# A change to a kernel

A Trainium2 kernel in raw Bass. Each change is traced through the code before it is run; then its result is given, and at the end why.

## The inputs

From the reference program:

~~~python
D_MODEL = 1024
BATCH = 1
SEQ = 256
DEPTH = 1
MIX_WIDTH = D_MODEL
CONV_WIDTH = MIX_WIDTH // 2
FFT_WIDTH = MIX_WIDTH - CONV_WIDTH
GROUP_DIM = 64
CONV_HEADS = CONV_WIDTH // GROUP_DIM
FFT_GROUPS = FFT_WIDTH // GROUP_DIM
IN_PROJ_WIDTH = 3 * CONV_WIDTH + FFT_WIDTH
CONV_K = 3
MEM_LEN = 256
XATTN_HEADS = 4
XATTN_HEAD_DIM = D_MODEL // XATTN_HEADS
N_EXPERTS = 32
TOP_K = 4
D_EXPERT = D_MODEL
SWIGLU_LIMIT = 7.0
SWIGLU_ALPHA = 1.702
ROW_BLOCK = 128
EPS = 1e-5
DEPTH_2 = 4
N_MIXERS = 3
ROPE_THETA = 500000.0
EPS_2 = 1e-6
Q_BLOCK = 128
MASK_VALUE = -1e30
A_HEADS = 8
A_HEAD_DIM = D_MODEL // A_HEADS // 2
A_V_DIM = 2 * A_HEAD_DIM
A_ROT = A_HEAD_DIM // 4
B_HEADS = 16
B_Q_RANK = 384
B_KV_RANK = 256
B_NOPE = 64
B_ROPE = 32
B_V = 64
C_GROUPS = ((128, 1), (512, 4), (2048, 16))
C_HEADS = 16
C_HEAD_DIM = 64
C_ROT = C_HEAD_DIM // 4
C_BLOCK = 64
FFN_DIM = -(-8 * D_MODEL // (3 * 256)) * 256
N_A = (DEPTH_2 + 2) // 3
N_B = (DEPTH_2 + 1) // 3
N_C = DEPTH_2 // 3
def setup_inputs(seed=0):
    out = dict(first_inputs(seed))
    for name, value in second_inputs(seed + 1).items():
        if name != "x":
            out[name + "_2"] = value
    return out
def setup_inputs(seed=0):
    import zlib
    import numpy as np
    out = dict(_drawn_inputs(seed))
    spreads = {}
    factors = {'norm_xattn': 8.0,
     'b_gate_up': 3.304,
     'b_down': 2.682,
     'final_norm_2': 2.829,
     'a_lambda_q2_2': 3.265,
     'a_subln_2': 3.262,
     'b_q_norm_2': 8.0,
     'b_kv_norm_2': 8.0}
    for name, (base, spread) in spreads.items():
        noise = np.random.default_rng([zlib.crc32(name.encode()), seed]).standard_normal(out[name].shape)
        drawn = base * np.exp(spread * noise) if base else spread * noise
        out[name] = jnp.asarray(drawn.astype(out[name].dtype))
    for name, factor in factors.items():
        out[name] = (out[name] * factor).astype(out[name].dtype)
    return out
~~~

## The kernel

This version passes the check below. Parts that the changes do not touch are left out, as marked.

~~~python
import math
import numpy as np
import concourse.bass as bass
from concourse import mybir
from contextlib import ExitStack
F32 = mybir.dt.float32
F32R = mybir.dt.float32r
I32 = mybir.dt.int32
ALU = mybir.AluOpType
ACT = mybir.ActivationFunctionType
AX = mybir.AxisListType
D = 1024
S = 256
P = 128
KB = D // P
NT = S // P
# ... lines 17 to 20 left out
TOP = 4
CAP = 64
LEVELS = S // CAP
ITEMS = E + 16
FB = 22
EPS1, EPS2 = 1e-5, 1e-6
LIMIT, ALPHA = 7.0, 1.702
R = 4
SR = 2
UW = 2048
# ... lines 31 to 94 left out
PRE = {"w_in": 0, "w_k": 8, "w_v": 12, "w_out": 16, "w_q": 20, "w_o": 24}
N_PRE = 28
# ... lines 97 to 102 stand in the diff
    for _n in _names:
        POST[_n, _l] = _at
# ... lines 105 to 107 left out
N_POST = _at
def program(nc, x, mem, consts, dft, params, pre, post, router, bgu, bdown, wgu, wdn, out):
    ctx = ExitStack()
    with ctx:
        def sb(name, shape, dt=F32):
            return ctx.enter_context(nc.sbuf_tensor(name, shape, dt))
        def sem(name):
            return ctx.enter_context(nc.semaphore(name))
# ... lines 116 to 119 left out
        hid_hi = sb("hid_hi", [P, 4, S], F32R)
        hid_lo = sb("hid_lo", [P, 4, S], F32R)
        w_hi = sb("w_hi", [P, SR, UW], F32R)
        w_lo = sb("w_lo", [P, SR, UW], F32R)
# ... lines 124 to 128 left out
        prob = sb("prob", [P, 2, 1536])
        probt = sb("probt", [P, 1536])
        sq = prob[:, :, :].rearrange("p a n -> p (a n)")[:, 0:KB * S].rearrange("p (k n) -> p k n", n=S)
        root = sb("root", [P, S])
        rstd = sb("rstd", [P, S])
        eps1 = sb("eps1", [P, 1])
        eps2 = sb("eps2", [P, 1])
# ... lines 136 to 141 left out
        bank = [ctx.enter_context(nc.psum_tensor(f"bank{b}", [P, 512], F32)) for b in range(8)]
        def c(name):
            a, n = CONST[name]
            return con[:, a:a + n]
        def g(name, k=0):
            return par[:, PARAM[name] + k:PARAM[name] + k + 1]
        def blocks(a, w=S):
            return a.rearrange("p (b n) -> p b n", n=w)
        def f32(a):
            return a.bitcast(F32)
        def area(at, n):
            return big[:, at * 256:(at + n) * 256]
        ones, ident = c("ones"), c("ident")
# ... lines 155 to 161 left out
        post_done, post_hi, post_lo = sem("post_unit_done"), sem("post_unit_rounded"), sem("post_unit_split")
        s_nhi, s_nlo = sem("norm_rounded"), sem("norm_split")
        s_osp = sem("att_out_rounded")
        s_evac = sem("tile_evacuated")
# ... lines 166 to 170 left out
        s_tab = sem("rope_table_scaled")
        s_link = sem("dve_step")
        s_raw, s_rot = sem("rope_raw"), sem("rope_rotated")
        s_fpq, s_fpe, s_fy = sem("fft_seq_done"), sem("fft_seq_copied"), sem("fft_group_done")
        s_sc, s_max, s_exp, s_prob, s_tr, s_pt, s_pv, s_o = (sem("att_" + n) for n in ("scores", "max", "exp", "prob", "turned", "probt", "pv", "out"))
# ... lines 176 to 185 left out
        POST_PH = Phase(post_in, post_hi, post_lo, post_done, N_POST)
# ... lines 187 to 191 left out
        def split_act(act, ph, u, i=0, per=0):
            if u >= ph.n:
                return
            w = ph.cols(u)
            act.wait_ge(ph.arrived[u % R], 16 * (u // R + 1) + i * (16 * per // R))
            if u >= SR:
                act.wait_ge(ph.done, u - SR + 1 + i * per)
            act.activation(w_hi[:, u % SR, 0:w], ring[:, u % R, 0:w], ACT.Copy).then_inc(ph.hi, 1)
        def split_dve(dve, ph, u, i=0, per=0):
            if u >= ph.n:
                return
            w = ph.cols(u)
            dve.wait_ge(ph.hi, u + 1 + i * per)
            dve.tensor_tensor(w_lo[:, u % SR, 0:w], ring[:, u % R, 0:w], f32(w_hi[:, u % SR, 0:w]), ALU.subtract).then_inc(ph.lo, 1)
        def wait_unit(pe, ph, u, i=0, per=0):
            pe.wait_ge(ph.lo, u + 1 + i * per)
        def products(pe, out, w, x, k0, k1, start, stop, **kw):
            for k in range(k0, k1):
                (wh, wl), (xh, xl) = w(k), x(k)
                pe.matmul(out, wh, xh, start=start and k == k0, stop=False, **kw)
                pe.matmul(out, wh, xl, start=False, stop=False, **kw)
                mm = pe.matmul(out, wl, xh, start=False, stop=stop and k == k1 - 1, **kw)
            return mm
# ... lines 215 to 274 left out
                dve.scalar_tensor_tensor(out[k], a, g(m["gain"][0], m["gain"][1] + k), rstd[:, :], ALU.mult, ALU.mult).then_inc(s_norm, 1)
# ... lines 276 to 278 left out
                    dve.tensor_tensor(m["lo"][k], out[k], f32(m["dst"][k]), ALU.subtract).then_inc(s_nlo, 1)
# ... lines 280 to 285 left out
        link = Link()
        JOBS = {}
        tiles_so_far = [0]
        def add_tiles(name, n):
            JOBS[name] = tiles_so_far[0]
            tiles_so_far[0] += n
            return JOBS[name]
        def tile_bank(t):
            return bank[4 + t % 4]
        def tile_free(pe, t, i=0, per=0):
            if t >= 4:
                pe.wait_ge(s_evac, t - 3 + i * per)
# ... lines 298 to 324 left out
        def project(pe, ph, u, t, kind, src, kc=KB, i=0, per=0, tper=None, between=None):
# ... lines 326 to 364 left out
            def reduce(self, dve):
                dve.wait_ge(s_hsq, 4 * self.j + 4)
                if self.j:
                    dve.wait_ge(s_hsum, self.j)
                dve.tensor_reduce(ssq[:, :], sq.rearrange("p k n -> p n k"), AX.X, ALU.add).then_inc(s_hss, 1)
# ... lines 370 to 379 left out
            def root(self, act):
                act.wait_ge(s_hsum, self.j + 1)
                if self.j:
                    act.wait_ge(s_hrstd, self.j)
                act.activation(hroot[:, :], bank[0][:, 0:S + 4], ACT.Sqrt, bias=self.eps[:, 0:1], scale=1.0 / D).then_inc(s_hroot, 1)
            def rstd(self, dve, tiles):
                dve.wait_ge(s_hroot, self.j + 1)
                if tiles:
                    dve.wait_ge(s_evac, tiles)
                dve.reciprocal(hrstd[:, :], hroot[:, :]).then_inc(s_hrstd, 1)
                dve.wait_ge(s_hrstd, self.j + 1)
        rows = hrstd[:, 0:S]
        rows2 = rows.unsqueeze(1).to_broadcast([P, 2, S])
        def column(t_):
            return hrstd[:, S + 2 * t_:S + 2 * t_ + 1]
        def hand_stage(h):
            def act_(act):
                for i in range(4):
                    h.hi(act, i)
                for i in range(4):
                    h.square(act, i)
            def dve_(dve):
                for i in range(4):
                    h.lo(dve, i)
            stage(act=act_, dve=dve_)
        def tile_done(eng, ph, u, i=0, per=0):
            eng.wait_ge(ph.done, u + 1 + i * per)
        his = [ht[:, k, :] for k in range(KB)]
        los = [hl[:, k, :] for k in range(KB)]
        hts = list(zip(his, los))
# ... lines 410 to 422 left out
        memt = blocks(area(40, 8))
        raw = probt[:, 0:1024].rearrange("p (a n) -> p a n", a=2)
# ... lines 425 to 433 stand in the diff
            STAGES.append(dict(pe=pe, act=act, dve=dve, sp=sp))
        def loads(ph, dram, u0, n, width=UW):
            def run(sp):
                for u in range(u0, u0 + n):
                    if u >= R:
                        sp.wait_ge(ph.lo, u - R + 1)
                    sp.dma_start(ring[:, u % R, 0:width], dram[u, :, 0:width]).then_inc(ph.arrived[u % R], 16)
            return run
        def splits_act(ph, u0, n):
            def run(act):
                for u in range(u0, u0 + n):
                    split_act(act, ph, u + SR)
# ... lines 446 to 452 stand in the diff
                for i in range(n):
                    if hand is not None and i == 0:
                        project_first(pe, ph, u0, t0, kinds[0], src, hand)
                    else:
                        project(pe, ph, u0 + i, t0 + i, kinds[i], src, kc, between=hand.total if hand is not None and i == 1 else None)
            def act_(act):
                for i in range(n):
                    split_act(act, ph, u0 + i + SR)
                    if hand is not None and i == 0:
                        hand.root(act)
            def dve_(dve):
                if hand is not None:
                    hand.reduce(dve)
                for i in range(n):
                    split_dve(dve, ph, u0 + i + SR)
                    if hand is not None and i == 0:
# ... lines 469 to 492 stand in the diff
            def act_(act):
                for i in range(4):
# ... lines 495 to 501 left out
            def dve_(dve):
# ... lines 503 to 527 left out
        att_count = dict(sc=0, mx=0, exp=0, prob=0, tr=0, pt=0, pv=0, o=0)
        def attention(name, heads, groups, twins, q, k, v, pv_parts, o_dst, scale, ready, masks=None, coef=None, o_free=None):
# ... lines 530 to 540 left out
            W = groups * S
# ... lines 542 to 563 left out
            def pr(h, w=0):
                return prob[:, h % 2, w * 512:w * 512 + NT * W].rearrange("p (t n) -> p t n", t=NT)
# ... lines 566 to 649 left out
            def turned(act, h):
                act.wait_ge(s_tr, base["tr"] + h + 1)
                if h >= 1:
                    act.wait_ge(s_pv, base["pv"] + h)
                for j in range(groups):
                    ins = act.activation(probt[:, j * 512:(j + 1) * 512], tbank(h, j)[:, :], ACT.Copy)
                ins.then_inc(s_pt, 1)
            def outs(dve, n):
# ... lines 658 to 665 left out
                if isinstance(o_dst(n), tuple):
                    hi, lo = o_dst(n)
# ... lines 668 to 673 left out
            def dve_(dve):
# ... lines 675 to 685 left out
            def act_(act):
                exps(act, 0)
                for h in range(heads):
                    if h + 1 < heads:
                        exps(act, h + 1)
                    turned(act, h)
            stage(pe=pe_, act=act_, dve=dve_)
            return base["o"] + (heads // 2 if pairs else heads)
        rope_count = [0]
# ... lines 695 to 705 stand in the diff
                return sum(1 for x_ in spec[:l] if x_[1])
            turned_at = [l for l in range(n) if spec[l][1]]
            def wait_two_before(eng, l, i):
                a = index(l)
                if a >= 2:
                    eng.wait_ge(s_evac, t0 + turned_at[a - 2] + 1 + i * n)
                elif r0 or times > 1 or t0:
                    eng.wait_ge(s_evac, t0 + i * n)
            def place(l, i):
# ... lines 715 to 739 left out
            def body_act(act, i):
                for l in range(n):
# ... lines 742 to 749 left out
                    act.activation(raw[:, r % 2, :], tile_bank(t0 + l)[:, :], ACT.Copy).then_inc(s_raw, 1)
            def body_dve(dve, i, base, dyn):
# ... lines 752 to 755 left out
                for l in range(n):
                    tb = tile_bank(t0 + l)
                    b2 = tb[:, :].rearrange("p (a n) -> p a n", a=2)
                    if not (first and l == 1):
                        split_dve(dve, ph, u0 + l + SR, i, n)
                    if first and l == 0:
# ... lines 762 to 769 stand in the diff
                            dve.tensor_copy(place(l, i), b2).then_inc(s_evac, 1)
                        else:
                            dve.tensor_scalar(place(l, i)[:, 0, :], tb[:, 0:S], column(0), None, ALU.mult)
                            dve.tensor_scalar(place(l, i)[:, 1, :], tb[:, S:2 * S], column(1), None, ALU.mult).then_inc(s_evac, 1)
                        continue
                    r = r0 + index(l)
                    dve.wait_ge(s_raw, r + 1 + i * per_r)
                    dve.wait_ge(s_evac, t0 + l + i * n)
                    dve.tensor_tensor(m1, blocks(raw[:, r % 2, :]), cos2, ALU.mult)
                    dve.wait_ge(s_rot, r + 1 + i * per_r)
# ... lines 780 to 786 stand in the diff
                body_pe(pe, 0)
                if times > 1:
                    with pe.Fori(1, times) as i:
                        body_pe(pe, i)
            def act_(act):
                body_act(act, 0)
                if times > 1:
                    with act.Fori(1, times) as i:
                        body_act(act, i)
            def dve_(dve):
                base = link.n
                body_dve(dve, 0, base, 0)
                if times > 1:
                    with dve.Fori(1, times) as i:
                        body_dve(dve, i, base, i * per_r)
                link.n = base + per_r * times
            def sp_(sp):
                if times == 1:
                    return loads(ph, dram, u0, n, kc * 256)(sp)
                with sp.Fori(0, times) as i:
                    for l in range(n):
                        u = u0 + l
# ... lines 809 to 815 stand in the diff
        gup = area(10, 2).rearrange("p (b n) -> p b n", n=S)
        sr2 = area(12, 2).rearrange("p (b n) -> p b n", n=S)
# ... lines 818 to 824 stand in the diff
            out_hand = Hand(gain, eps, lambda eng, i: eng.wait_ge(s_evac, x0 + i + 1)) if gain else None
            def gu(q):
# ... lines 827 to 834 left out
            def out_unit(pe, j, i=0):
# ... lines 836 to 841 left out
                wh, wl = (w_[:, u % SR, :].rearrange("p (k n) -> p k n", k=2) for w_ in (w_hi, w_lo))
# ... lines 843 to 866 left out
            def pe_(pe):
                each(pe, step_pe)
                out_unit(pe, FB // 2 - 1)
# ... lines 870 to 895 left out
            def act_(act):
# ... lines 897 to 904 left out
            def scale_gate(dve, q, i):
# ... lines 906 to 908 left out
                tb = tile_bank(t0 + q)
# ... lines 910 to 912 left out
            def hidden(dve, q, i, base):
                k = base + q + i * TP
                dve.wait_ge(s_sig, g0 + q + 1 + i * TP)
                dve.tensor_tensor(sr2[:, q % 2, :], sgm[:, q % 2, :], rows, ALU.mult).then_inc(s_link, 1)
# ... lines 917 to 919 left out
                dve.tensor_tensor(full[:, q % 2, :], gup[:, q % 2, :], sr2[:, q % 2, :], ALU.mult).then_inc(s_full, 1)
            def split_hidden(dve, q, i, base):
# ... lines 922 to 928 stand in the diff
                    split_dve(dve, POST_PH, gu(0) + SR)
                    hand.rstd(dve, t0)
# ... lines 931 to 946 left out
            def dve_(dve):
# ... lines 948 to 987 left out
        stage(pe=lambda pe: pe.wait_ge(s_const, 48), act=first_act, dve=first_dve, sp=first_sp)
        lamw = sb("lamw", [P, 64])
        lam_e = sb("lam_e", [P, 8])
        lam_neg = sb("lam_neg", [P, 2])
        sub_g = sb("sub_g", [P, 2])
# ... lines 993 to 1011 left out
        stage(dve=lam_dve, act=lam_act)
        wait_x = lambda eng, k: eng.wait_ge(s_x, 16)
        def first_splits(ph, sp=None):
# ... lines 1015 to 1024 left out
        dests = [blocks(area(2 * i, 2)) for i in range(6)] + [u_tok[:, :, 0:256], u_tok[:, :, 256:512]]
# ... lines 1026 to 1058 left out
        stage(pe=fft_pe, act=fft_act, dve=conv_dve)
# ... lines 1060 to 1063 left out
        ys_ = rounded("mix", 0, 8)
# ... lines 1065 to 1068 left out
        o_n = attention("xattn", 4, 1, 1,
                        lambda h, j, t_: [qx[2 * h + a][:, t_ * P:(t_ + 1) * P] for a in range(2)],
                        lambda h, j: [kx[2 * h + a] for a in range(2)],
                        lambda h, ch, part: vx[:, ch, h * 256 + part * P:h * 256 + (part + 1) * P], "two",
                        lambda n: (ht[:, 2 * n:2 * n + 2, :], hl[:, 2 * n:2 * n + 2, :]), 256 ** -0.5, lambda pe: pe.wait_ge(s_evac, t_q))
# ... lines 1074 to 1095 left out
        def rt(k, w=64):
# ... lines 1097 to 1196 left out
            def turn(f, i):
                pe.wait_ge(m_gue, 4 * i + f + 3)
                pe.wait_ge(m_u, 4 * i + f + 1)
                for c_ in range(2):
                    mm = pe.transpose(bank[4 + f % 2][:, c_ * P:(c_ + 1) * P], gu_s[f % 2][:, c_ * P:(c_ + 1) * P], ident)
                mm.then_inc(m_th, 1)
# ... lines 1203 to 1282 left out
        def moe_dve(dve):
# ... lines 1284 to 1381 left out
            with dve.Fori(0, n) as i:
# ... lines 1383 to 1392 left out
                for b_ in range(4):
# ... lines 1394 to 1396 left out
                    dve.tensor_tensor(o, o, bank[(0, 1, 4, 5)[b_]][:, :].rearrange("p (a n) -> p a n", a=2), ALU.add).then_inc(m_add, 1)
            dve.wait_ge(m_add, 4 * n + 4)
            dve.memset(over[:, 60:61], 0.0).then_inc(s_big, 1)
        stage(pe=moe_pe, act=moe_act, dve=moe_dve, sp=moe_sp)
# ... lines 1401 to 1409 stand in the diff
                hand_stage(h_a)
# ... lines 1411 to 1454 stand in the diff
                s_kr, s_krd = sem("k_rope_rotated"), sem("k_rope_ready")
                def kr_pe(pe, t=t):
                    pe.wait_ge(s_evac, t)
                    pe.matmul(bank[1][:, 0:S], c("rot_b"), area(5, 1), start=True, stop=True).then_inc(s_kr, 1)
                def kr_dve(dve):
# ... lines 1460 to 1462 left out
                    dve.tensor_tensor(area(6, 1), area(14, 1), area(15, 1), ALU.add).then_inc(s_krd, 1)
# ... lines 1464 to 1467 left out
                spec = [("T", i >= 4, 16 + 2 * i, 0) for i in range(6)]
# ... lines 1469 to 1474 left out
                o_n = attention("b", 16, 1, 1,
# ... lines 1476 to 1480 left out
                h_f = resid_stage("b_o", POST_PH, post, POST["b_o", l], ob_, lambda pe, o_n=o_n: pe.wait_ge(s_o, o_n), *h_ffn)
# ... lines 1482 to 1499 left out
        stage(sp=last_sp)
# ... lines 1501 to 1523 left out
def lay_out(inputs):
# ... lines 1525 to 1531 left out
    def units(w, names=None):
        K, N = w.shape
        u = w.reshape(K // P, P, N // 256, 256).transpose(2, 1, 0, 3).reshape(N // 256, P, -1)
        out = np.zeros((u.shape[0], P, UW), np.float32)
        out[:, :, :u.shape[2]] = u
        return list(out)
# ... lines 1538 to 1541 left out
        return w.reshape(KB, P, 2, f // P, P).transpose(3, 1, 0, 2, 4).reshape(f // P, P, UW)
    def rows(w):
        return w.reshape(-1, 2, P, D).transpose(0, 2, 1, 3).reshape(-1, P, UW)
# ... lines 1545 to 1551 stand in the diff
            q = a["b_w_qb_2"][0].reshape(384, 16, 96)
            order = [4 * b + o for b in range(4) for o in (0, 2, 1, 3)]
            post += units(np.concatenate([q[:, :, :64].reshape(384, 1024), q[:, order, 64:].reshape(384, 512)], 1))
# ... lines 1555 to 1564 left out
    lam = np.concatenate([a[f"a_lambda_{n}_2"][l] for l in range(2) for n in ("q1", "k1", "q2", "k2")])
# ... lines 1566 to 1591 left out
~~~

## The check

Each version is built for the chip and then run in the instruction-level simulator with its race detector on. The run must end, and the outputs must be finite and agree with the reference within bounds. A version can fail by a data race, a semaphore race, a deadlock, NaN or inf, wrong values, a read of memory that it has not written, or a refusal by the build. The simulator fills memory that was never written with NaN and refuses most reads of bytes that still belong to an earlier tile. The race detector takes semaphore waits and drains, with what follows from them, as order. Queue order serves between TensorE's matmuls and transposes, except in the row-tile case below; on another engine it does not order a compute instruction's write after an earlier compute instruction's read, whatever the distance. It also counts as data races, when nothing orders them, two engines on one PSUM bank and 32-partition quadrant, reads included; two matmuls from different row tiles of one tiling mode into one bank and quadrant; and two Pool instructions in which different Q7 cores both read or both write the same 16 partitions, the cores being counted from each operand's start partition. A wait on an engine's compute instruction covers its earlier compute instructions. Most reads of SBUF or PSUM bytes last written under another tensor's name are refused, padding included.

## Change 1, to the kernel above

~~~diff
--- before.py
+++ after.py
@@ -97,6 +97,7 @@
 POST = {}
 _at = 0
 LAYER_UNITS = {"a_qkv": 12, "a_o": 4, "b_a": 3, "b_q": 6, "b_k": 4, "b_v": 4, "b_o": 4, "c_qkv": 36, "c_o": 4}
+A_ORDER = [0, 4, 8, 1, 5, 2, 6, 9, 3, 7, 10, 11]
 LAYERS = [["a_qkv", "a_o"], ["b_a", "b_q", "b_k", "b_v", "b_o"], ["c_qkv", "c_o"], ["a_qkv", "a_o"]]
 FFN_UNITS = FB + FB // 2
 for _l, _names in enumerate(LAYERS):
@@ -425,9 +426,9 @@
         flat = prob[:, :, :].rearrange("p a n -> p (a n)")
         scaled = flat[:, 0:512]
         m1, m2 = (blocks(flat[:, at:at + 512]) for at in (2048, 2560))
-        def rounded(name, hi, lo):
+        def rounded(name, hi, lo, pairs=True):
             a = [nc.alloc_sbuf_tensor_at(name + n, [P, KB, S], F32R, offset=big_at + at * S * 4) for n, at in (("_hi", hi), ("_lo", lo))]
-            return [(a[0][:, k, :], a[1][:, k, :]) for k in range(KB)]
+            return [(a[0][:, k, :], a[1][:, k, :]) for k in range(KB)] if pairs else a
         xadds = [0]
         STAGES = []
         def stage(pe=None, act=None, dve=None, sp=None):
@@ -446,7 +447,8 @@
             return run
         def copy_stage(name, ph, dram, u0, kinds, src, src_ready, dests, kc=KB, hand=None):
             n = len(kinds)
-            t0 = add_tiles(name, n)
+            pad = -n % 4
+            t0 = add_tiles(name, n + pad)
             def pe_(pe):
                 if hand is None:
                     src_ready(pe)
@@ -469,24 +471,27 @@
                         hand.rstd(dve, t0)
                     tile_done(dve, ph, u0 + i)
                     tb = tile_bank(t0 + i)
+                    inc = 1 + pad if i == n - 1 else 1
                     if scale[0] is None:
-                        dve.tensor_copy(dests[i], tb[:, :].rearrange("p (a n) -> p a n", a=2)).then_inc(s_evac, 1)
+                        dve.tensor_copy(dests[i], tb[:, :].rearrange("p (a n) -> p a n", a=2)).then_inc(s_evac, inc)
                     elif kinds[i] == "T":
-                        dve.tensor_tensor(dests[i], tb[:, :].rearrange("p (a n) -> p a n", a=2), rows2, ALU.mult).then_inc(s_evac, 1)
+                        dve.tensor_tensor(dests[i], tb[:, :].rearrange("p (a n) -> p a n", a=2), rows2, ALU.mult).then_inc(s_evac, inc)
                     else:
                         dve.tensor_scalar(dests[i][:, 0, :], tb[:, 0:S], column(0), None, ALU.mult)
-                        dve.tensor_scalar(dests[i][:, 1, :], tb[:, S:2 * S], column(1), None, ALU.mult).then_inc(s_evac, 1)
+                        dve.tensor_scalar(dests[i][:, 1, :], tb[:, S:2 * S], column(1), None, ALU.mult).then_inc(s_evac, inc)
             scale = [hand or (True if src_ready == "scaled" else None)]
             if src_ready == "scaled":
                 src_ready = none
             stage(pe=pe_, dve=dve_, act=act_, sp=loads(ph, dram, u0, n, kc * 256))
-            return t0 + n
-        def resid_stage(name, ph, dram, u0, src, src_ready, gain=None, eps=None):
+            return t0 + n + pad
+        def resid_stage(name, ph, dram, u0, src, src_ready, gain=None, eps=None, pe_body=None):
             t0 = add_tiles(name, 4)
             x0 = xadds[0]
             xadds[0] += 4
             hand = Hand(gain, eps, lambda eng, i: eng.wait_ge(s_evac, t0 + i + 1)) if gain else None
             def pe_(pe):
+                if pe_body is not None:
+                    return pe_body(pe, t0)
                 src_ready(pe)
                 for i in range(4):
                     project(pe, ph, u0 + i, t0 + i, "T", src)
@@ -695,11 +700,15 @@
         table_count = [0]
         def rope_stage(name, ph, dram, u0, spec, src, src_ready, rot, tabs, kc=KB, times=1, step=0, hand=None):
             n = len(spec)
-            t0 = add_tiles(name, n * times)
+            pad = -(n * times) % 4
+            t0 = add_tiles(name, n * times + pad)
             r0 = rope_count[0]
             per_r = sum(1 for x_ in spec if x_[1])
             rope_count[0] += per_r * times
             R_ = rot
+            tables0 = table_count[0]
+            if hand is not None:
+                table_count[0] += 1
             tabs_ = tabs if hand is None else scaled
             cos2, sin2 = (tabs_[:, a * S:(a + 1) * S].unsqueeze(1).to_broadcast([P, 2, S]) for a in range(2))
             def index(l):
@@ -762,8 +771,7 @@
                         split_dve(dve, ph, u0 + 1 + SR, i, n)
                         hand.rstd(dve, t0)
                         dve.tensor_tensor(blocks(scaled), blocks(tabs), rows2, ALU.mult).then_inc(s_tab, 1)
-                        dve.wait_ge(s_tab, 1 + table_count[0])
-                        table_count[0] += 1
+                        dve.wait_ge(s_tab, tables0 + 1)
                     if not spec[l][1]:
                         tile_done(dve, ph, u0 + l, i, n)
                         if hand is None:
@@ -780,7 +788,7 @@
                     dve.tensor_tensor(m2, blocks(bank[1 + r % 2][:, :]), sin2, ALU.mult).then_inc(s_link, 1)
                     k += 1
                     dve.wait_ge(s_link, base + k + dyn)
-                    dve.tensor_tensor(place(l, i), m1, m2, ALU.add).then_inc(s_evac, 1)
+                    dve.tensor_tensor(place(l, i), m1, m2, ALU.add).then_inc(s_evac, 1 + pad if l == n - 1 else 1)
             def pe_(pe):
                 if hand is None:
                     src_ready(pe)
@@ -809,7 +817,383 @@
                         sp.wait_ge(ph.lo, u - R + 1 + i * n)
                         sp.dma_start(ring[:, u % R, :], dram[bass.ds(i * n + u, 1), :, :].rearrange("a p n -> (a p) n")).then_inc(ph.arrived[u % R], 16)
             stage(pe=pe_, act=act_, dve=dve_, sp=sp_)
-            return t0 + n * times
+            return t0 + n * times + pad
+        sa = sb("diff_small", [P, 64])
+        s_sqr, s_stat, s_rt, s_rs, s_sca, s_ot, s_oh = (sem("diff_" + n) for n in ("squared", "stat", "root", "rstd", "scaled", "out_turned", "out_rounded"))
+        diff_pairs = [0]
+        def diff_stage(l, hand, lam, o_hi, o_lo):
+            U = POST["a_qkv", l]
+            t0 = add_tiles(("a_qkv", l), 12)
+            b0 = dict(att_count)
+            for key in ("sc", "mx", "exp", "prob", "tr", "pt", "pv"):
+                att_count[key] += 8
+            att_count["o"] += 4
+            p0 = diff_pairs[0]
+            diff_pairs[0] += 4
+            r0 = rope_count[0]
+            rope_count[0] += 8
+            tables0 = table_count[0]
+            table_count[0] += 1
+            scale = 64 ** -0.5
+            TURNED = {0: 0, 1: 1, 3: 2, 4: 3, 5: 4, 6: 5, 8: 6, 9: 7}
+            V_UNIT = (2, 7, 10, 11)
+            K_UNIT = (1, 4, 6, 9)
+            Q_PLACE = {0: 0, 1: 8, 3: 2, 4: 10, 5: 4, 6: 12, 8: 6, 9: 14}
+            va = area(16, 8).rearrange("p (t n) -> p t n", t=NT)
+            otok = area(36, 2).rearrange("p (a n) -> p a n", n=P)
+            junk = area(56, 8).rearrange("p (a n) -> p a n", n=P)
+            def pr(h, w=0):
+                return area(24 + 4 * (h % 2) + 2 * w, 2).rearrange("p (t n) -> p t n", t=NT)
+            def pt(h):
+                return area(32 + 2 * (h % 2), 2)
+            def ubank(n):
+                return bank[4 + n % 3]
+            def c_max(h, w):
+                return 4 * (h % 2) + 2 * w
+            def c_s0(h):
+                return 8 + h % 4 * 2
+            def c_s1(h):
+                return 16 + 2 * (h % 2)
+            def c_ssq(h):
+                return 32 + h % 4 * 2
+            C_R1, C_C, C_V, C_RT, C_RS = 20, 24, 28, 40, 44
+            def half(pe, n, h):
+                u = U + n
+                if h == 0:
+                    wait_unit(pe, POST_PH, u)
+                    if n >= 3:
+                        pe.wait_ge(s_evac, t0 + n - 2)
+                    else:
+                        tile_free(pe, t0 + n)
+                wh, wl = (w_[:, u % SR, :].rearrange("p (k n) -> p k n", k=KB) for w_ in (w_hi, w_lo))
+                o = ubank(n)[:, h * S:(h + 1) * S]
+                if n in V_UNIT:
+                    mm = products(pe, o, lambda k: (hts[k][0][:, h * P:(h + 1) * P], hts[k][1][:, h * P:(h + 1) * P]), lambda k: (wh[:, k, :], wl[:, k, :]), 0, KB, True, True)
+                else:
+                    mm = products(pe, o, lambda k: (wh[:, k, h * P:(h + 1) * P], wl[:, k, h * P:(h + 1) * P]), lambda k: hts[k], 0, KB, True, True)
+                if h:
+                    mm.then_inc(post_done, 1)
+            def rot(pe, n):
+                r = r0 + TURNED[n]
+                pe.wait_ge(s_raw, r + 1)
+                if TURNED[n]:
+                    before = [m for m in TURNED if TURNED[m] == TURNED[n] - 1][0]
+                    pe.wait_ge(s_evac, t0 + before + 1)
+                pe.matmul(bank[7][:, :], c("rot_ac"), raw[:, r % 2, :], start=True, stop=True).then_inc(s_rot, 1)
+            def scores(pe, h):
+                pe.wait_ge(s_evac, t0 + K_UNIT[h // 2] + 1)
+                if h:
+                    pe.wait_ge(s_exp, b0["exp"] + h)
+                for t in range(NT):
+                    for w in range(2):
+                        mm = pe.matmul(bank[w][:, t * S:(t + 1) * S], area(h, 1)[64 * w:64 * w + 64, t * P:(t + 1) * P], area(8 + h, 1)[64 * w:64 * w + 64, :], start=True, stop=True)
+                mm.then_inc(s_sc, 1)
+            def turn(pe, h):
+                pe.wait_ge(s_prob, b0["prob"] + h + 1)
+                if h:
+                    pe.wait_ge(s_pt, b0["pt"] + h)
+                for ch in range(2):
+                    for t in range(NT):
+                        mm = pe.transpose(bank[2][:, ch * S + t * P:ch * S + (t + 1) * P], pr(h)[:, t, ch * P:(ch + 1) * P], ident)
+                mm.then_inc(s_tr, 1)
+            def times_v(pe, h):
+                pe.wait_ge(s_pt, b0["pt"] + h + 1)
+                pe.wait_ge(s_evac, t0 + V_UNIT[h // 2] + 1)
+                if h % 2 == 0 and h:
+                    pe.wait_ge(s_o, b0["o"] + h // 2)
+                for t in range(NT):
+                    o = bank[3][:, (h % 2) * S + t * P:(h % 2) * S + (t + 1) * P]
+                    for ch in range(2):
+                        mm = pe.matmul(o, pt(h)[:, ch * S + t * P:ch * S + (t + 1) * P], va[:, ch, h * P:(h + 1) * P], start=(ch == 0), stop=(ch == 1))
+                mm.then_inc(s_pv, 1)
+            def turn_out(pe, p):
+                pe.wait_ge(s_sca, p0 + p + 1)
+                for a in range(4):
+                    mm = pe.transpose(bank[3][:, a * P:(a + 1) * P], otok[:, a, :], ident)
+                mm.then_inc(s_ot, 1)
+            def pe_(pe):
+                project_first(pe, POST_PH, U, t0, "T", hts, hand)
+                half(pe, 1, 0)
+                hand.total(pe)
+                half(pe, 1, 1)
+                rot(pe, 0)
+                half(pe, 2, 0)
+                half(pe, 2, 1)
+                rot(pe, 1)
+                half(pe, 3, 0)
+                half(pe, 3, 1)
+                scores(pe, 0)
+                half(pe, 4, 0)
+                rot(pe, 3)
+                half(pe, 4, 1)
+                scores(pe, 1)
+                half(pe, 5, 0)
+                rot(pe, 4)
+                turn(pe, 0)
+                half(pe, 5, 1)
+                times_v(pe, 0)
+                scores(pe, 2)
+                half(pe, 6, 0)
+                rot(pe, 5)
+                turn(pe, 1)
+                half(pe, 6, 1)
+                times_v(pe, 1)
+                scores(pe, 3)
+                half(pe, 7, 0)
+                rot(pe, 6)
+                turn(pe, 2)
+                half(pe, 7, 1)
+                turn_out(pe, 0)
+                scores(pe, 4)
+                half(pe, 8, 0)
+                times_v(pe, 2)
+                turn(pe, 3)
+                half(pe, 8, 1)
+                times_v(pe, 3)
+                scores(pe, 5)
+                half(pe, 9, 0)
+                rot(pe, 8)
+                turn(pe, 4)
+                half(pe, 9, 1)
+                turn_out(pe, 1)
+                turn(pe, 5)
+                half(pe, 10, 0)
+                rot(pe, 9)
+                half(pe, 10, 1)
+                scores(pe, 6)
+                half(pe, 11, 0)
+                times_v(pe, 4)
+                times_v(pe, 5)
+                half(pe, 11, 1)
+                turn(pe, 6)
+                scores(pe, 7)
+            def raw_copy(act, n):
+                r = r0 + TURNED[n]
+                tile_done(act, POST_PH, U + n)
+                if TURNED[n] >= 2:
+                    before = [m for m in TURNED if TURNED[m] == TURNED[n] - 2][0]
+                    act.wait_ge(s_evac, t0 + before + 1)
+                else:
+                    act.wait_ge(s_evac, t0)
+                act.activation(raw[:, r % 2, :], ubank(n)[:, :], ACT.Copy).then_inc(s_raw, 1)
+            def exps(act, h):
+                act.wait_ge(s_max, b0["mx"] + h + 1)
+                if h >= 2:
+                    act.wait_ge(s_tr, b0["tr"] + h - 1)
+                for w in range(2):
+                    for t in range(NT):
+                        m = c_max(h, w) + t
+                        s_ = (c_s1(h) if w else c_s0(h)) + t
+                        ins = act.activation(pr(h, w)[:, t, :], bank[w][:, t * S:(t + 1) * S], ACT.Exp, bias=sa[:, m:m + 1], scale=scale, accum_out=sa[:, s_:s_ + 1])
+                ins.then_inc(s_exp, 1)
+            def turned(act, h):
+                act.wait_ge(s_tr, b0["tr"] + h + 1)
+                if h >= 2:
+                    act.wait_ge(s_pv, b0["pv"] + h - 1)
+                act.activation(pt(h), bank[2][:, :], ACT.Copy).then_inc(s_pt, 1)
+            def squares(act, h):
+                act.wait_ge(s_pv, b0["pv"] + h // 2 * 2 + 2)
+                for t in range(NT):
+                    s_ = c_ssq(h) + t
+                    ins = act.activation(junk[:, 2 * h + t, :], bank[3][:, (h % 2) * S + t * P:(h % 2) * S + (t + 1) * P], ACT.Square, accum_out=sa[:, s_:s_ + 1])
+                ins.then_inc(s_sqr, 1)
+            def roots(act, p):
+                act.wait_ge(s_stat, p0 + p + 1)
+                act.activation(sa[:, C_RT:C_RT + 4], sa[:, C_V:C_V + 4], ACT.Sqrt).then_inc(s_rt, 1)
+            def out_hi(act, p):
+                act.wait_ge(s_ot, p0 + p + 1)
+                act.activation(o_hi[:, 2 * p:2 * p + 2, :], blocks(bank[3][:, :]), ACT.Copy, scale=sub_g[:, lam:lam + 1]).then_inc(s_oh, 1)
+            def act_(act):
+                split_act(act, POST_PH, U + 2)
+                raw_copy(act, 0)
+                split_act(act, POST_PH, U + 3)
+                hand.root(act)
+                raw_copy(act, 1)
+                split_act(act, POST_PH, U + 4)
+                raw_copy(act, 3)
+                split_act(act, POST_PH, U + 5)
+                exps(act, 0)
+                raw_copy(act, 4)
+                split_act(act, POST_PH, U + 6)
+                exps(act, 1)
+                turned(act, 0)
+                raw_copy(act, 5)
+                split_act(act, POST_PH, U + 7)
+                exps(act, 2)
+                turned(act, 1)
+                raw_copy(act, 6)
+                split_act(act, POST_PH, U + 8)
+                squares(act, 0)
+                squares(act, 1)
+                exps(act, 3)
+                turned(act, 2)
+                roots(act, 0)
+                split_act(act, POST_PH, U + 9)
+                exps(act, 4)
+                out_hi(act, 0)
+                turned(act, 3)
+                raw_copy(act, 8)
+                split_act(act, POST_PH, U + 10)
+                exps(act, 5)
+                squares(act, 2)
+                squares(act, 3)
+                turned(act, 4)
+                roots(act, 1)
+                raw_copy(act, 9)
+                split_act(act, POST_PH, U + 11)
+                out_hi(act, 1)
+                turned(act, 5)
+                split_act(act, POST_PH, U + 12)
+                exps(act, 6)
+                squares(act, 4)
+                squares(act, 5)
+                split_act(act, POST_PH, U + 13)
+                turned(act, 6)
+                exps(act, 7)
+                roots(act, 2)
+                out_hi(act, 2)
+                turned(act, 7)
+                squares(act, 6)
+                squares(act, 7)
+                roots(act, 3)
+                out_hi(act, 3)
+            cos2, sin2 = (scaled[:, a * S:(a + 1) * S].unsqueeze(1).to_broadcast([P, 2, S]) for a in range(2))
+            def rope(dve, n):
+                r = r0 + TURNED[n]
+                dve.wait_ge(s_raw, r + 1)
+                dve.wait_ge(s_evac, t0 + n)
+                dve.tensor_tensor(m1, blocks(raw[:, r % 2, :]), cos2, ALU.mult)
+                dve.wait_ge(s_rot, r + 1)
+                link(dve.tensor_tensor(m2, blocks(bank[7][:, :]), sin2, ALU.mult), dve)
+                dve.tensor_tensor(blocks(area(Q_PLACE[n], 2)), m1, m2, ALU.add).then_inc(s_evac, 1)
+            def values(dve, p):
+                n = V_UNIT[p]
+                tile_done(dve, POST_PH, U + n)
+                dve.tensor_scalar(va[:, 0, p * S:(p + 1) * S], ubank(n)[:, 0:S], column(0), None, ALU.mult)
+                dve.tensor_scalar(va[:, 1, p * S:(p + 1) * S], ubank(n)[:, S:2 * S], column(1), None, ALU.mult).then_inc(s_evac, 1)
+            def maxes(dve, h):
+                dve.wait_ge(s_sc, b0["sc"] + h + 1)
+                for w in range(2):
+                    m = c_max(h, w)
+                    ins = dve.tensor_reduce(sa[:, m:m + 2], blocks(bank[w][:, :]), AX.X, ALU.max)
+                link(ins, dve)
+                m = c_max(h, 0)
+                dve.tensor_scalar(sa[:, m:m + 4], sa[:, m:m + 4], -scale, None, ALU.mult).then_inc(s_max, 1)
+            def combine(dve, h):
+                dve.wait_ge(s_exp, b0["exp"] + h + 1)
+                r, c_ = C_R1 + 2 * (h % 2), C_C + 2 * (h % 2)
+                link(dve.reciprocal(sa[:, r:r + 2], sa[:, c_s1(h):c_s1(h) + 2]), dve)
+                link(dve.scalar_tensor_tensor(sa[:, c_:c_ + 2], sa[:, c_s0(h):c_s0(h) + 2], lam_neg[:, lam:lam + 1], sa[:, r:r + 2], ALU.mult, ALU.mult), dve)
+                for t in range(NT):
+                    ins = dve.scalar_tensor_tensor(pr(h)[:, t, :], pr(h, 1)[:, t, :], sa[:, c_ + t:c_ + t + 1], pr(h)[:, t, :], ALU.mult, ALU.add)
+                ins.then_inc(s_prob, 1)
+            def stats(dve, p):
+                a, q = c_s0(2 * p), c_ssq(2 * p)
+                dve.wait_ge(s_sqr, 2 * (p0 + p) + 2)
+                if p0 + p:
+                    dve.wait_ge(s_rt, p0 + p)
+                link(dve.scalar_tensor_tensor(sa[:, C_V:C_V + 4], sa[:, a:a + 4], EPS2, sa[:, a:a + 4], ALU.mult, ALU.mult), dve)
+                dve.scalar_tensor_tensor(sa[:, C_V:C_V + 4], sa[:, q:q + 4], 1.0 / P, sa[:, C_V:C_V + 4], ALU.mult, ALU.add).then_inc(s_stat, 1)
+            def out_scale(dve, p):
+                dve.wait_ge(s_rt, p0 + p + 1)
+                dve.reciprocal(sa[:, C_RS:C_RS + 4], sa[:, C_RT:C_RT + 4]).then_inc(s_rs, 1)
+                dve.wait_ge(s_rs, p0 + p + 1)
+                if p0 + p:
+                    dve.wait_ge(s_ot, p0 + p)
+                for a in range(4):
+                    ins = dve.tensor_scalar(otok[:, a, :], bank[3][:, a * P:(a + 1) * P], sa[:, C_RS + a:C_RS + a + 1], None, ALU.mult)
+                ins.then_inc(s_sca, 1)
+            def out_lo(dve, p):
+                dve.wait_ge(s_oh, p0 + p + 1)
+                dve.scalar_tensor_tensor(o_lo[:, 2 * p:2 * p + 2, :], blocks(bank[3][:, :]), sub_g[:, lam:lam + 1], f32(o_hi[:, 2 * p:2 * p + 2, :]), ALU.mult, ALU.subtract).then_inc(s_o, 1)
+            def dve_(dve):
+                hand.reduce(dve)
+                split_dve(dve, POST_PH, U + 2)
+                split_dve(dve, POST_PH, U + 3)
+                hand.rstd(dve, t0)
+                dve.tensor_tensor(blocks(scaled), blocks(c("cs_ac")), rows2, ALU.mult).then_inc(s_tab, 1)
+                dve.wait_ge(s_tab, tables0 + 1)
+                rope(dve, 0)
+                rope(dve, 1)
+                values(dve, 0)
+                split_dve(dve, POST_PH, U + 4)
+                maxes(dve, 0)
+                split_dve(dve, POST_PH, U + 5)
+                rope(dve, 3)
+                combine(dve, 0)
+                maxes(dve, 1)
+                split_dve(dve, POST_PH, U + 6)
+                rope(dve, 4)
+                combine(dve, 1)
+                maxes(dve, 2)
+                split_dve(dve, POST_PH, U + 7)
+                rope(dve, 5)
+                combine(dve, 2)
+                maxes(dve, 3)
+                split_dve(dve, POST_PH, U + 8)
+                stats(dve, 0)
+                rope(dve, 6)
+                combine(dve, 3)
+                out_scale(dve, 0)
+                values(dve, 1)
+                maxes(dve, 4)
+                split_dve(dve, POST_PH, U + 9)
+                out_lo(dve, 0)
+                combine(dve, 4)
+                maxes(dve, 5)
+                split_dve(dve, POST_PH, U + 10)
+                stats(dve, 1)
+                rope(dve, 8)
+                combine(dve, 5)
+                out_scale(dve, 1)
+                split_dve(dve, POST_PH, U + 11)
+                out_lo(dve, 1)
+                rope(dve, 9)
+                values(dve, 2)
+                maxes(dve, 6)
+                split_dve(dve, POST_PH, U + 12)
+                combine(dve, 6)
+                stats(dve, 2)
+                values(dve, 3)
+                maxes(dve, 7)
+                out_scale(dve, 2)
+                split_dve(dve, POST_PH, U + 13)
+                combine(dve, 7)
+                out_lo(dve, 2)
+                stats(dve, 3)
+                out_scale(dve, 3)
+                out_lo(dve, 3)
+            stage(pe=pe_, act=act_, dve=dve_, sp=loads(POST_PH, post, U, 12))
+            def blocks_of(pe, u, o, k0, k1):
+                wh, wl = (w_[:, u % SR, :].rearrange("p (k n) -> p k n", k=KB) for w_ in (w_hi, w_lo))
+                for k in range(k0, k1):
+                    for h in range(2):
+                        mm = products(pe, o[:, h * S:(h + 1) * S], lambda k_: (wh[:, k_, h * P:(h + 1) * P], wl[:, k_, h * P:(h + 1) * P]),
+                                      lambda k_: (o_hi[:, k_, :], o_lo[:, k_, :]), k, k + 1, k == 0 and h == 0, k == KB - 1, skip_group_check=True)
+                if k1 == KB:
+                    mm.then_inc(post_done, 1)
+            def out_body(pe, x0):
+                u = U + 12
+                pe.wait_ge(s_evac, t0 + 12)
+                wait_unit(pe, POST_PH, u)
+                pe.wait_ge(s_o, b0["o"] + 2)
+                blocks_of(pe, u, tile_bank(x0), 0, 4)
+                turn_out(pe, 2)
+                turn(pe, 7)
+                wait_unit(pe, POST_PH, u + 1)
+                blocks_of(pe, u + 1, tile_bank(x0 + 1), 0, 2)
+                times_v(pe, 6)
+                times_v(pe, 7)
+                blocks_of(pe, u, tile_bank(x0), 4, 6)
+                blocks_of(pe, u + 1, tile_bank(x0 + 1), 2, 6)
+                turn_out(pe, 3)
+                pe.wait_ge(s_o, b0["o"] + 4)
+                blocks_of(pe, u, tile_bank(x0), 6, 8)
+                blocks_of(pe, u + 1, tile_bank(x0 + 1), 6, 8)
+                o_pairs = [(o_hi[:, k, :], o_lo[:, k, :]) for k in range(KB)]
+                for i in (2, 3):
+                    project(pe, POST_PH, u + i, x0 + i, "T", o_pairs)
+            return out_body
         sgm = area(4, 2).rearrange("p (b n) -> p b n", n=S)
         gsc = area(6, 2).rearrange("p (b n) -> p b n", n=S)
         full = area(8, 2).rearrange("p (b n) -> p b n", n=S)
@@ -818,7 +1202,7 @@
         sig_count = [0]
         def ffn_stage(l, hand, gain, eps):
             u0 = POST["ffn", l]
-            t0 = add_tiles(("ffn", l), FB)
+            t0 = add_tiles(("ffn", l), FB + 2)
             g0 = sig_count[0]
             sig_count[0] += FB
             x0 = add_tiles(("ffn_x", l), 4)
@@ -922,7 +1306,7 @@
                 dve.wait_ge(s_hid, g0 + q + 1 + i * TP)
                 if q >= 4:
                     dve.wait_ge(post_done, ou(q // 2 - 2) + 1 + i * UP)
-                dve.tensor_tensor(hid_lo[:, q % 4, :], full[:, q % 2, :], f32(hid_hi[:, q % 4, :]), ALU.subtract).then_inc(s_evac, 1)
+                dve.tensor_tensor(hid_lo[:, q % 4, :], full[:, q % 2, :], f32(hid_hi[:, q % 4, :]), ALU.subtract).then_inc(s_evac, 3 if q == FB - 1 else 1)
             def step_dve(dve, j, i, base):
                 if j == 0:
                     hand.reduce(dve)
@@ -1401,9 +1785,7 @@
         moe_stage = lambda eng, k: eng.wait_ge(s_big, 1)
         first_splits(POST_PH)
         n_fin = norm_stage("first_final", xts, xts, ("norm_final", 0), D, eps1, moe_stage, none)
-        oa_, ob_, oc_ = rounded("a_out", 40, 48), rounded("b_out", 44, 52), ys_
-        sl = dict(sq=sem("subln_squared"), sm=sem("subln_summed"), rt=sem("subln_root"), rd=sem("subln_ready"), nm=sem("subln_scaled"), hi=sem("subln_rounded"))
-        sl_n = [0]
+        oa_, ob_, oc_ = rounded("a_out", 40, 48, False), rounded("b_out", 44, 52), ys_
         for l in range(4):
             if l == 0:
                 h_a = Hand(("attn", 0), eps2, lambda eng, i: norm_ready(eng, n_fin, 2 * i + 1))
@@ -1411,44 +1793,8 @@
             h_ffn = (("ffn", 8 * l), eps2)
             if l in (0, 3):
                 lam = 0 if l == 0 else 1
-                spec = [("T", True, 2 * i) for i in range(8)] + [("N", False, (16, i)) for i in range(4)]
-                t = rope_stage(f"a_qkv{l}", POST_PH, post, POST["a_qkv", l], [(*x_, 0) for x_ in spec], hts, none, c("rot_ac"), c("cs_ac"), hand=h_a)
-                va = area(16, 8).rearrange("p (t n) -> p t n", t=NT)
-                oa = [area(24 + h, 1) for h in range(8)]
-                o_n = attention(f"a{l}", 8, 1, 2,
-                                lambda h, j, t_: [area(h, 1)[64 * j:64 * j + 64, t_ * P:(t_ + 1) * P]],
-                                lambda h, j: [area(8 + h, 1)[64 * j:64 * j + 64, :]],
-                                lambda h, ch, part: va[:, ch, h * P:(h + 1) * P], "one",
-                                lambda n: oa[n], 64 ** -0.5, lambda pe, t=t: pe.wait_ge(s_evac, t), coef=lam_neg[:, lam:lam + 1])
-                def sub_act(act, k=sl_n[0], o_n=o_n):
-                    for h in range(8):
-                        act.wait_ge(s_o, o_n - 8 + h + 1)
-                        act.activation(sq[:, h, :], oa[h], ACT.Square).then_inc(sl["sq"], 1)
-                    for b in range(4):
-                        act.wait_ge(sl["sm"], 4 * k + b + 1)
-                        act.activation(area(32 + 2 * b, 2), bank[b][:, :], ACT.Sqrt, bias=eps2[:, 0:1], scale=1.0 / P).then_inc(sl["rt"], 1)
-                    for h in range(8):
-                        act.wait_ge(sl["nm"], 8 * k + h + 1)
-                        act.activation(oa_[h][0], oa[h], ACT.Copy).then_inc(sl["hi"], 1)
-                def sub_pe(pe, k=sl_n[0], o_n=o_n):
-                    pe.wait_ge(s_o, o_n)
-                    for h in range(8):
-                        pe.wait_ge(sl["sq"], 8 * k + h + 1)
-                        mm = pe.matmul(bank[h // 2][:, (h % 2) * S:(h % 2 + 1) * S], ones, sq[:, h, :], start=True, stop=True)
-                        if h % 2:
-                            mm.then_inc(sl["sm"], 1)
-                def sub_dve(dve, k=sl_n[0], lam=lam):
-                    for b in range(4):
-                        dve.wait_ge(sl["rt"], 4 * k + b + 1)
-                        link(dve.reciprocal(area(32 + 2 * b, 2), area(32 + 2 * b, 2)), dve)
-                        for h in (2 * b, 2 * b + 1):
-                            dve.scalar_tensor_tensor(oa[h], oa[h], sub_g[:, lam:lam + 1], area(32 + h, 1), ALU.mult, ALU.mult).then_inc(sl["nm"], 1)
-                    for h in range(8):
-                        dve.wait_ge(sl["hi"], 8 * k + h + 1)
-                        dve.tensor_tensor(oa_[h][1], oa[h], f32(oa_[h][0]), ALU.subtract).then_inc(sl["rd"], 1)
-                sl_n[0] += 1
-                stage(act=sub_act, pe=sub_pe, dve=sub_dve)
-                h_f = resid_stage(f"a_o{l}", POST_PH, post, POST["a_o", l], oa_, lambda pe, n=sl_n[0]: pe.wait_ge(sl["rd"], 8 * n), *h_ffn)
+                out_body = diff_stage(l, h_a, lam, *oa_)
+                h_f = resid_stage(f"a_o{l}", POST_PH, post, POST["a_o", l], None, None, *h_ffn, pe_body=out_body)
             elif l == 1:
                 t = copy_stage("b_a", POST_PH, post, POST["b_a", l], "TTT", hts, none, [blocks(area(2 * i, 2)) for i in range(3)], hand=h_a)
                 lat = lambda eng, k, t=t: eng.wait_ge(s_evac, t)
@@ -1545,7 +1891,8 @@
     post = []
     for l in range(4):
         if l in (0, 3):
-            post += units(a["a_w_qkv_2"][l // 3]) + units(a["a_w_o_2"][l // 3])
+            qkv = units(a["a_w_qkv_2"][l // 3])
+            post += [qkv[n] for n in A_ORDER] + units(a["a_w_o_2"][l // 3])
         elif l == 1:
             w = a["b_w_a_2"][0]
             post += units(np.concatenate([w[:, :640], w[:, 640:], w[:, 640:], w[:, 640:], w[:, 640:]], 1))
~~~

### Trace

1. The hunks, in order.
 - `A_ORDER` permutes the 12 a_qkv units; `lay_out` applies it.
 - `rounded(..., pairs)` may return the two F32R handles.
 - `copy_stage` and `rope_stage` pad tile counts to multiples of 4; the last `s_evac` increment grows by `pad`.
 - `resid_stage` takes `pe_body`.
 - The `s_tab` count moves to `tables0`.
 - `diff_stage` is new: `sa` [128,64], seven semaphores, areas 0-39 and 56-63, `o_hi`/`o_lo` at 40 and 48, all eight banks.
 - `ffn_stage` counts FB+2 tiles; its last increment is 3.
 - The A layers call `diff_stage`; the `sl` stage goes.

2. Is the padding consistent? A `b_a` copy with n=3 has pad 1: increments 1, 1, 2, total 4, as reserved. `b_q` has n=6, pad 2, and its last l=5 is turned, so the final add carries 3. A looped rope would add `pad` on every trip; c_qkv has 36 units, and 36 % 4 = 0. `tile_free` waits for t-3, which a jump over pad tiles satisfies. In the ffn, `3 if q == FB - 1` needs a call with q=21. The lines calling `split_hidden` are left out; `out_unit(pe, FB // 2 - 1)` shows a global index at the tail, but the DVE call is not visible.

3. Why alignment matters: `project_first` takes its tile at t0, and the consumers read `ubank(0)` = bank 4. The visible counts are 28 PRE units, 4, 8, 12, 24 and 36 tiles, so t0 % 4 = 0 follows for what is printed. Units 0, 1, 2 use banks 4, 5, 6; bank 7 serves `rot`. In layer 0 tile t0-1 held bank 7; `rot(0)` waits `s_raw`, whose `raw_copy(0)` waited `s_evac, t0`.

4. Unit mapping. `A_ORDER` = 0,4,8,1,5,2,6,9,3,7,10,11. n=0 gives Q places 0,1; n=1 gives original 4, K place 8; n=4 gives 5, place 10; n=9 gives 7, place 14. V units 2,7,10,11 are originals 8-11. All agree with `Q_PLACE`, `K_UNIT` and `V_UNIT`. DVE evacuates 0,1,2,3,4,5,6,7,8,9,10,11 in that order, so every `t0 + n + 1` wait means unit n.

5. Deadlock, first trips. PE runs unit 0, half of 1, total, the rest of 1, then `rot(0)` needs raw 1. ACT splits U+2 after unit 0, then copies. DVE does reduce, split U+2, split U+3 (ACT after unit 1), `rstd`, table, `rope(0)`. PE `half(2)` needs lo U+3, already given; `rot(1)` needs evac t0+1. `scores(0)` needs t0+2. `half(5)` needs lo U+6 from split U+5, which DVE issues after `maxes(0)`; scores 0 is earlier on PE. No cycle so far.

6. Middle trip. `turn_out(0)` needs `s_sca` 1: DVE passes `stats(0)` (two squares, after `times_v(1)`), `rope(6)` (rot 6 already issued), `combine(3)` (exps 3, after scores 3), then `roots(0)`, which follows `turned(2)` and `turn(2)`. All precede `turn_out(0)` on PE. `times_v(2)` needs evac t0+8 and `s_o` 1: DVE does `values(1)`, `maxes(4)` (scores 4 already issued), split U+9 (unit 7 done), `out_lo(0)`; ACT does `exps(4)` and `out_hi(0)`. It proceeds.
 `turn_out(1)` needs `rope(8)`, `combine(5)` and `roots(1)`, the last behind `turned(4)`; `turn(4)` precedes it. `scores(6)` needs t0+10: split U+11 after unit 9, `out_lo(1)`, `rope(9)`, with `rot(9)` issued.

7. Last trips. `half(11,0)` needs lo U+12 and t0+9. `times_v(4)` needs values(2), pt 5 and `s_o` 2. `turn(6)` needs `combine(6)`, after split U+12, which needs unit 10. `scores(7)` follows. ACT split U+13 needs unit 11, done. In `out_body`, `turn_out(2)` needs `out_scale(2)`, behind `maxes(7)`; `scores(7)` is earlier. `turn(7)` needs `combine(7)`, behind split U+13. `times_v(6)` needs `s_o` 3: `out_lo(2)` after `combine(7)`, and `out_hi(2)` after `exps(7)`. `turn_out(3)` and `s_o` 4 follow. Nothing waits on a later item.

8. PSUM conflicts. Banks 0/1: `scores` waits `s_exp`, and exps waits `s_max`, so DVE has finished. The two row tiles write different banks, `bank[w]`. For `scores(0)` over the total in bank 0, t0+2 follows `hand.rstd`, hence the root. Bank 2: `turn` waits `s_pt`. Bank 3: squares wait for both pvs, stats for both squares, `turn_out` for `s_sca`, `out_lo` for `s_oh`, and the next `times_v` for `s_o`. Bank 7: `rot` waits for the previous rope's evac. Banks 4-6: `half(n)` waits t0+n-2, which covers unit n-3.

9. Written bits. `blocks_of` sets start only for k=0, h=0. The PSUM page of the Trainium skill says `first_mm` clears the whole bank's bits, and a later flagless matmul then overwrites, so h=1 begins correctly. Its intervening work uses other banks. k 0-3 needs `s_o` 2, k 4-5 comes after `times_v(6)` saw `s_o` 3, and k 6-7 after 4.

10. SBUF reuse. `exps(4)` overwrites `c_s0` of head 0; `stats(0)` precedes `maxes(4)`, whose `s_max` is awaited. `C_C` of h-2: exps(h) waited `s_tr` h-1, which followed `s_prob`. `C_RS`: `reciprocal` rewrites it before the `s_ot` wait; are the previous `tensor_scalar` reads done? `s_rt` p+1 follows `s_stat`, which covers earlier DVE instructions. `C_V` has `s_rt`; `C_RT` is rewritten after `s_stat`, behind the earlier `reciprocal`. `c_ssq` of head 0 is rewritten by squares(4) after `s_pv` 6, behind `s_o` 2. `otok` has `s_ot`. `m1` is reused only after `s_evac, t0 + n`. `raw` waits two evacs back, `pt` waits `s_pv`.

11. `sa` columns: 0-7 max, 8-15 s0, 16-19 s1, 20-23, 24-27, 28-31, 32-39 squares, 40-43, 44-47. No overlap, and each column is written before it is read. `junk` is never read; its 16 slices fit 2048 columns. The width of `big` is left out; `b_out_lo` already reaches area 59, and the last four areas rest on an unseen line.

12. Values. P0 + lam_neg·(s0/s1)·P1 is s0 times the wanted output; `C_V` = EPS2·s0² + ssq/128, so the root cancels s0. `turn_out` puts the head dimension on partitions, where `sub_g` applies. `out_hi` uses Copy with a pointer scale; the ScalarE page permits a [128,1] scale. No DVE operation takes two PSUM inputs.

13. Counts: attention bases grow by 8 and `o` by 4, matching the increments; ropes by 8. Splits U+2 to U+13 hand U+14 on to the resid stage. The `sl` waits are gone along with their stage.

14. Nothing found fails on the printed lines. The riskiest new access is `C_RS`, closed by `dve.wait_ge(s_rt, p0 + p + 1)`. The unseen ffn tail call and the width of `big` are the residual risk. The forecast is a pass.

Verdict before the run: it passes the check (chance of passing: 80 in 100).

### Result

The version passed the check. It also gave the right result on a Trainium2 chip.

## Why change 1 passed

A near version failed with a data race:

~~~text
PsumBankConflict: PSUM bank conflict (core 0): Activation READ(bank3) and the earlier PE WRITE(bank3) both use PSUM bank 3, partitions 0-31, and nothing orders them: the earlier instruction is PE instruction #5653 and engine Activation is only synchronized with PE instructions through #5649.
Prior Instruction I-3463 :  PE Matmult out=[dt.float32@bank3_set+384:[[512, 128], [1, 128]]] in=[dt.float32@big_set+5504:[[18432, 128], [1, 128]], dt.float32@big_set+9088:[[18432, 128], [1, 128]]] start_tensor_calc=False stop_tensor_calc=True tile_size=(128, 128) tile_position=(0, 0)  update:S[att_pv]++1
[cut]
~~~

From that version to this one:

~~~diff
--- before.py
+++ after.py
@@ -707,4 +707,7 @@
             rope_count[0] += per_r * times
             R_ = rot
+            tables0 = table_count[0]
+            if hand is not None:
+                table_count[0] += 1
             tabs_ = tabs if hand is None else scaled
             cos2, sin2 = (tabs_[:, a * S:(a + 1) * S].unsqueeze(1).to_broadcast([P, 2, S]) for a in range(2))
@@ -769,6 +772,5 @@
                         hand.rstd(dve, t0)
                         dve.tensor_tensor(blocks(scaled), blocks(tabs), rows2, ALU.mult).then_inc(s_tab, 1)
-                        dve.wait_ge(s_tab, 1 + table_count[0])
-                        table_count[0] += 1
+                        dve.wait_ge(s_tab, tables0 + 1)
                     if not spec[l][1]:
                         tile_done(dve, ph, u0 + l, i, n)
@@ -991,5 +993,5 @@
                 act.activation(pt(h), bank[2][:, :], ACT.Copy).then_inc(s_pt, 1)
             def squares(act, h):
-                act.wait_ge(s_pv, b0["pv"] + h + 1)
+                act.wait_ge(s_pv, b0["pv"] + h // 2 * 2 + 2)
                 for t in range(NT):
                     s_ = c_ssq(h) + t
@@ -1018,9 +1020,9 @@
                 raw_copy(act, 5)
                 split_act(act, POST_PH, U + 7)
-                squares(act, 0)
                 exps(act, 2)
                 turned(act, 1)
                 raw_copy(act, 6)
                 split_act(act, POST_PH, U + 8)
+                squares(act, 0)
                 squares(act, 1)
                 exps(act, 3)
@@ -1033,6 +1035,6 @@
                 raw_copy(act, 8)
                 split_act(act, POST_PH, U + 10)
+                exps(act, 5)
                 squares(act, 2)
-                exps(act, 5)
                 squares(act, 3)
                 turned(act, 4)
~~~

The tightest place is PSUM bank 3. Heads 2p and 2p+1 write its two halves, and ACT squares each half. The bank is shared, so disjoint columns do not help: the check and the PSUM page both count two engines in one bank and quadrant.

`act.wait_ge(s_pv, b0["pv"] + h // 2 * 2 + 2)` holds every square until both heads' products are finished. The near version waited for `h + 1` only.

Its message fits `times_v(3)`. Output offset 384 is an odd head with t=1. 5504 = 4096 + 1024 + 3·128 is head 3 of `va`. 9088 = 8704 + 256 + 128 is `pt(3)`. The reader is likely `squares(2)`: it followed `split_act(act, POST_PH, U + 10)`, which had waited for unit 8, the product just before the four matmuls of `times_v(3)`. That matches #5649 against #5653.

`exps(act, 5)` now also precedes `squares(act, 2)`, and `scores(pe, 5)` follows `times_v(pe, 3)`. `squares(act, 0)` had to move: with the stronger wait, before `turned(act, 1)`, it would wait for `times_v(1)`, which needs that very copy (not run).

The trace in hindsight. Step 8 decided it: "squares wait for both pvs" closes bank 3 correctly, and step 6 places `stats(0)` after `times_v(1)`. Step 1 is false in "areas 0-39": `otok` is `area(36, 2)`, so the lower range ends at 37. The other counts hold. Step 14 ranks `C_RS` as riskiest, while the near run failed on bank 3.

The ffn tail in step 2 and the width of `big` in step 11 rested on left-out lines. The pass settles the first for this check; the near message's row of 18432 floats is 72 areas, enough for `junk` up to area 63. The tile alignment in step 3 leaned partly on unprinted counts, and the pass agrees with it.

To carry over. When two heads share a PSUM bank by column halves, check that the reader of one half waits for the TensorE writes to the other half too, or that those writes wait for the reader, and that the stronger wait does not stand before work those writes need.
